# A change to a kernel

A Trainium2 kernel in raw Bass. Each change is traced through the code before it is run; then its result is given, and at the end why.

## The inputs

From the reference program:

~~~python
D_MODEL = 1024
BATCH = 1
SEQ = 512
DEPTH = 1
CONV_WIDTH = 512
CONV_KERNEL = 31
N_HEADS = 8
QK_NOPE_DIM = 64
QK_ROPE_DIM = 32
V_HEAD_DIM = 64
Q_LORA_RANK = 384
KV_LORA_RANK = 256
ROPE_THETA = 10000.0
Q_BLOCK = 128
QK_HEAD_DIM = QK_NOPE_DIM + QK_ROPE_DIM
MLA_WIDTH = N_HEADS * V_HEAD_DIM
D_FF = 2816
FFN_KERNEL = 3
N_BRANCHES = 2
NORM_EPS = 1e-6
IN_SPLITS = (2 * CONV_WIDTH, Q_LORA_RANK, KV_LORA_RANK, QK_ROPE_DIM, N_BRANCHES * D_MODEL)
D_IN = 2 * CONV_WIDTH + Q_LORA_RANK + KV_LORA_RANK + QK_ROPE_DIM + N_BRANCHES * D_MODEL
ATT_HEADS = 8
ATT_HEAD_DIM = 128
KV_LATENT = 256
IDX_HEADS = 8
IDX_DIM = 64
TOPK_MAX = 256
ATT_SCALE = ATT_HEAD_DIM ** -0.5
INDEX_SCALE = (IDX_HEADS ** -0.5) * (IDX_DIM ** -0.5)
DN_HEADS = 8
DN_DK = 128
DN_DV = 128
CONV_WIDTH_2 = 4
CHUNK = 64
N_GROUPS = 4
EXPERTS_PER_GROUP = 8
N_EXPERTS = N_GROUPS * EXPERTS_PER_GROUP
EXPERT_TOPK = 2
EXPERT_FF = 512
MOE_BLOCK = 128
LN_EPS = 1e-5
RMS_EPS = 1e-6
N_IN = sum(COL_SIZES)
def setup_inputs(seed=0):
    out = dict(first_inputs(seed))
    for name, value in second_inputs(seed + 1).items():
        if name != "x":
            out[name + "_2"] = value
    return out
def setup_inputs(seed=0):
    import zlib
    import numpy as np
    out = dict(_drawn_inputs(seed))
    spreads = {}
    factors = {'norm1_g': 4.662,
     'conv_dw_b': 3.056,
     'conv_ln_g': 4.217,
     'conv_ln_b': 4.872,
     'b_conv_out': 3.364,
     'q_norm_g': 8.0,
     'kv_norm_g': 8.0,
     'norm2_g': 3.224,
     'ffn_dw_b': 3.06,
     'b_ada_2': 3.941,
     'kv_norm_g_2': 8.0,
     'dn_norm_g_2': 26.552}
    for name, (base, spread) in spreads.items():
        noise = np.random.default_rng([zlib.crc32(name.encode()), seed]).standard_normal(out[name].shape)
        drawn = base * np.exp(spread * noise) if base else spread * noise
        out[name] = jnp.asarray(drawn.astype(out[name].dtype))
    for name, factor in factors.items():
        out[name] = (out[name] * factor).astype(out[name].dtype)
    return out
~~~

## The kernel

This version passes the check below. Parts that the changes do not touch are left out, as marked.

~~~python
from contextlib import ExitStack
import numpy as np
import concourse.bass as bass
from concourse import mybir
ACT = mybir.ActivationFunctionType
ALU = mybir.AluOpType
AX = mybir.AxisListType
F32 = mybir.dt.float32
I32 = mybir.dt.int32
BF16 = mybir.dt.bfloat16
U32 = mybir.dt.uint32
P = 128
S = 512
TT = S // P
D = 1024
DT = D // P
CW, CK = 512, 31
CT = CW // P
# ... lines 19 to 21 left out
FF = 2816
FT = FF // P
RING = 4
CHUNK = 16
PART = 32
BANKS = 8
SUM_SLOTS = 7
# ... lines 29 to 37 stand in the diff
        self.jobs = []
        self.number = {}
        self.banks = {}
        self.held = {}
        self.holder = [None] * BANKS
        self.claimed = [0] * BANKS
        self.claims = 0
        self.pair_at = []
        self.pair_of = {}
        self.rotation(range(BANKS))
        self.emptied = {}
        self.count = {"act": 0, "dve": 0}
        self.first = {}
        self.last_user = {}
    def weights(self, blocks):
        at = len(self.blocks)
# ... lines 54 to 58 left out
    def rotation(self, plain, pairs=()):
        self.plain = sorted(plain, key=lambda b: self.claimed[b])
        self.twins = sorted(pairs, key=lambda b: self.claimed[b])
# ... lines 62 to 67 left out
    def pair(self, first, second, blocks, between=lambda: None):
        self.align(CHUNK)
        at = self.weights(blocks[0] + blocks[1])
        bank = self.twins[0]
        self.twins = self.twins[1:] + [bank]
        for j, (name, i, engine) in enumerate((first, second)):
            self.pair_of[name, i] = len(self.pair_at)
            self.job(name, i, engine, shared=(at, CHUNK), bank=bank + j)
            if j == 0:
                between()
        self.pair_at.append(at)
    def job(self, name, i, engine, blocks=None, shared=None, bank=None):
        if bank is None:
            bank = self.plain[0]
            self.plain = self.plain[1:] + [bank]
        self.claim(name, i, bank)
        n = len(self.jobs)
        self.jobs.append((name, i, engine))
        self.number[name, i] = n
        self.count[engine] += 1
        self.emptied[name, i] = (engine, self.count[engine])
        if blocks is not None:
            at, many = self.weights(blocks), len(blocks)
        elif shared is not None:
            at, many = shared
        else:
            return
        self.first[name, i] = at
        for c in range(at // CHUNK, (at + many - 1) // CHUNK + 1):
            self.last_user[c] = n
def column_blocks(weight, rows, cols):
    return [(weight, k, cols) for k in range(rows // P)]
def span(a, n=P):
    return ("cols", a, n)
# ... lines 102 to 108 left out
def plan_first(p):
    kr = 2 * CW + QR + KVR
    g0 = kr + ROPE
    p.job("ss1", 0, "act")
    for t in range(CT):
        p.job("cgate", t, "act", column_blocks("w_in", D, span(CW + t * P)))
        p.job("cval", t, "dve", column_blocks("w_in", D, span(t * P)))
    for t in range(QR // P):
        p.job("qc", t, "act", column_blocks("w_in", D, span(2 * CW + t * P)))
    for t in range(KVR // P):
        p.job("kvc", t, "act", column_blocks("w_in", D, span(2 * CW + QR + t * P)))
    p.job("ssq", 0, "act")
    p.job("kr", 0, "dve", column_blocks("w_in", D, ("rope", None, kr)))
    p.job("sskv", 0, "act")
    for h in range(H1):
        base = h * (NOPE + ROPE)
        p.job("uq", h, "dve", column_blocks("w_uq", QR, ("rope", base, base + NOPE)))
    for i in range(H1 // 2):
        p.job("uk", i, "act", column_blocks("w_ukv", KVR, ("pair", 2 * i * P, (2 * i + 1) * P)))
# ... lines 128 to 131 left out
    n = H1 * TT
    for i in range(n + 2):
        if i < n:
            p.job("sc", i, "act")
        if 1 <= i <= n:
            p.job("pt", i - 1, "act" if i % 2 else "dve")
        if i >= 2:
# ... lines 139 to 156 stand in the diff
    p.rotation((6, 7), (0, 2, 4))
    for t in range(1, FT):
        p.pair(("fg", t, "dve"), ("fu", t, "dve"),
               [column_blocks("w_ffn_up", D, span(at + t * P)) for at in (0, FF)])
    p.rotation(range(BANKS))
    for t in range(DT):
        p.job("fd", t, "dve", column_blocks("w_ffn_down", FF, span(t * P)))
# ... lines 164 to 188 left out
        for j, at in enumerate((C_WI, C_A, C_B)):
# ... lines 190 to 195 left out
def experts_array(inputs):
    gate, up = inputs["w_gate_2"][0], inputs["w_up_2"][0]
# ... lines 198 to 214 left out
    at = 0
# ... lines 216 to 228 left out
        at, n = VECS[name]
# ... lines 230 to 250 left out
class Core:
    def __init__(self, nc, ctx, plan, args):
# ... lines 253 to 261 left out
        self.arena = self.sb("arena", [P, ARENA])
# ... lines 263 to 266 left out
        rows = nc.dram_tensor("expert_rows", [NB * SLOTS, D], F32, kind="Internal").ap()
# ... lines 268 to 276 left out
    def sem(self, name):
        if name not in self.sems:
            self.sems[name] = self.ctx.enter_context(self.nc.semaphore(name))
        return self.sems[name]
    def vec(self, name, i=0):
        at = VECS[name][0] + i
        return self.vecs[:, at:at + 1]
    def view(self, at, *shape):
        n = int(np.prod(shape))
        assert at + n <= ARENA, (at, n)
        v = self.arena[:, at:at + n]
        if len(shape) == 2:
            return v.rearrange("p (a b) -> p a b", a=shape[0])
        if len(shape) == 3:
            return v.rearrange("p (a b c) -> p a b c", a=shape[0], b=shape[1])
        return v
    def bank(self, name, i):
        return self.ps[:, self.plan.banks[name, i], :]
# ... lines 295 to 298 left out
    def finished(self, name, i):
        return self.sem("job_done"), self.plan.number[name, i] + 1
    def put_away(self, name, i):
        who, value = self.plan.emptied[name, i]
        return self.sem("emptied_" + who), value
# ... lines 304 to 306 left out
    def weight(self, at, n=1):
# ... lines 308 to 315 left out
    def mixed(self, at=None):
        v = self.ring[:, 3 * PART * P:4 * PART * P] if at is None else self.arena[:, at:at + PART * P]
        return v.rearrange("p (j k s) -> p j k s", j=4, k=4)
    def emptied(self, who, name, i):
        self.given[who] += 1
        assert self.plan.emptied[name, i] == (who, self.given[who]), (name, i, who)
        return self.sem("emptied_" + who)
ARENA = 34936 + 64
X_, H_, BIG_ = 0, 4096, 8192
U_ = BIG_ + FT * S
CV_ = U_ + CT * (S + CK - 1)
C_ = CV_ + CT * S
SQ_ = C_ + 3072
RS_ = SQ_ + 4 * S
TAB_ = RS_ + S
TMP_ = TAB_ + S
O_ = TMP_ + 6 * S
# ... lines 333 to 335 left out
G1_ = BIG_ + 4096
# ... lines 337 to 344 left out
def weight_sums(c, v, n):
    at = c.plan.pair_at[n]
    w11, w12, w21, w22 = (c.weight(at + 4 * j, 4) for j in range(4))
    s1, s2, s4 = (c.summed(n, j) for j in range(3))
    v.wait_ge(*c.landed(at))
    if n >= 2:
        v.wait_ge(c.sem("pair_second"), n - 1)
    v.tensor_tensor(s1, w21, w22, ALU.add)
    v.drain()
    v.tensor_tensor(s2, s1, w11, ALU.subtract)
    v.tensor_tensor(w21, w11, w21, ALU.subtract)
    v.drain()
    v.tensor_tensor(s4, w12, s2, ALU.subtract).then_inc(c.sem("weight_sums"), 1)
def moving_sums(c, v, rows, mixed):
    b11, b12, b21, b22 = (rows[:, 4 * k:4 * k + 4, s * HALF_S:(s + 1) * HALF_S] for k in range(2) for s in range(2))
    t1, t2, t3, t4 = (mixed[:, j] for j in range(4))
    v.tensor_tensor(t1, b12, b11, ALU.subtract).then_inc(c.sem("moving_sums"), 1)
    v.tensor_tensor(t3, b22, b12, ALU.subtract).then_inc(c.sem("moving_sums"), 1)
    v.drain()
    v.tensor_tensor(t2, b22, t1, ALU.subtract).then_inc(c.sem("moving_sums"), 1)
    v.drain()
    v.tensor_tensor(t4, b21, t2, ALU.subtract).then_inc(c.sem("moving_sums"), 1)
class Halves:
    def __init__(self, c, first, second, rows, mixed, sums):
        self.c, self.first, self.second = c, first, second
        self.n = c.plan.pair_of[first]
        self.at = c.plan.pair_at[self.n]
        self.rows, self.mixed, self.sums = rows, mixed, sums
        a, b = c.bank(*first), c.bank(*second)
        self.c11, self.c12 = a[:, 0:HALF_S], a[:, HALF_S:S]
        self.c21, self.c22 = b[:, 0:HALF_S], b[:, HALF_S:S]
def pair_product(pe, out, weights, moving, first=False):
# ... lines 377 to 380 left out
def pair_opens(c, pe, h, fresh):
# ... lines 382 to 389 left out
    pe.wait_ge(c.sem("weight_sums"), h.n + 1)
    pe.wait_ge(c.sem("moving_sums"), h.sums + 1)
    pair_product(pe, h.c12, c.summed(h.n, 0), h.mixed[:, 0]).then_inc(c.sem("pair_opened"), 1)
def pair_second(c, pe, h):
    pe.wait_ge(c.sem("pair_seeded"), h.n + 1)
    pe.wait_ge(c.sem("moving_sums"), h.sums + 3)
    pair_product(pe, h.c22, c.summed(h.n, 1), h.mixed[:, 1])
    pair_product(pe, h.c11, c.weight(h.at + 4, 4), h.rows[:, 4:8, 0:HALF_S]).then_inc(c.sem("pair_second"), 1)
def pair_third(c, pe, h):
    pe.wait_ge(c.sem("pair_upper"), h.n + 1)
    pair_product(pe, h.c22, c.weight(h.at + 8, 4), h.mixed[:, 2]).then_inc(c.sem("pair_third"), 1)
    pair_product(pe, h.c12, c.summed(h.n, 2), h.rows[:, 4:8, HALF_S:S]).then_inc(c.sem("job_done"), 1)
def pair_closes(c, pe, h):
    pe.wait_ge(c.sem("pair_lower"), h.n + 1)
    pe.wait_ge(c.sem("moving_sums"), h.sums + 4)
    pair_product(pe, h.c21, c.weight(h.at + 12, 4), h.mixed[:, 3]).then_inc(c.sem("job_done"), 1)
def pairs_pe(c, pe, pairs, fresh=3, closed=lambda j: None):
    pair_opens(c, pe, pairs[0], fresh > 0)
    for j, h in enumerate(pairs):
        pair_second(c, pe, h)
        if j:
            pair_closes(c, pe, pairs[j - 1])
            closed(j - 1)
        if j + 1 < len(pairs):
            pair_opens(c, pe, pairs[j + 1], j + 1 < fresh)
        pair_third(c, pe, h)
# ... lines 416 to 422 stand in the diff
    a.activation(c.aside(h.n), h.c12, ACT.Copy).then_inc(c.sem("pair_seeded"), 1)
def pair_upper(c, v, h):
    v.wait_ge(c.sem("pair_second"), h.n + 1)
    v.tensor_tensor(h.c12, h.c22, c.aside(h.n), ALU.add).then_inc(c.sem("pair_upper"), 1)
def pair_lower(c, v, h):
    v.wait_ge(c.sem("pair_third"), h.n + 1)
    v.tensor_copy(h.c21, h.c22)
    v.tensor_tensor(h.c22, h.c22, c.aside(h.n), ALU.add).then_inc(c.sem("pair_lower"), 1)
def first_pe(c, pe):
    x, h = c.view(X_, DT, S), c.view(H_, DT, S)
    qn, kvn = c.view(C_, 3, S), c.view(C_ + 3 * S, 2, S)
    qT, kT, v = c.view(BIG_, H1, S), c.view(BIG_ + 4096, H1, S), c.view(BIG_ + 8192, TT, S)
# ... lines 435 to 437 left out
    cv, mg, act = c.view(CV_, CT, S), c.view(BIG_, DT, S), c.view(BIG_, FT, S)
    sq_used = c.sem("squares_used")
    squares = [0, 0]
    def gemm(name, i, rhs, tiles, ready=None, since=0):
        if c.reused(name, i):
            pe.wait_ge(*c.bank_free(name, i))
        bank, at = c.bank(name, i), c.plan.first[name, i]
        for k in range(tiles):
            if k == 0 or (at + k) % CHUNK == 0:
                pe.wait_ge(*c.landed(at + k))
            if ready:
                pe.wait_ge(c.sem(ready), since + k + 1)
            m = pe.matmul(bank, c.weight(at + k), rhs(k), start=k == 0, stop=k == tiles - 1)
        m.then_inc(c.sem("job_done"), 1)
    def column_sum(name, k, tiles):
        if k == 0 and c.reused(name, 0):
            pe.wait_ge(*c.bank_free(name, 0))
        squares[0] += 1
        pe.wait_ge(c.sem("squares"), squares[0])
        m = pe.matmul(c.bank(name, 0), c.ones[:, :], sq[:, k % 4, :], start=k == 0, stop=k == tiles - 1)
        m.then_inc(c.sem("job_done") if k == tiles - 1 else sq_used, 1)
# ... lines 459 to 481 left out
    for t in range(TT):
        pe.wait_ge(*c.bank_free("v", t))
        bank = c.bank("v", t)
        pe.wait_ge(*c.landed(c.plan.first["v", t]))
# ... lines 486 to 515 left out
                m = pe.matmul(bank[:, 0:VD], probT[:, j % 2, k, :], v[:, k, hd * VD:(hd + 1) * VD],
                              start=k == 0, stop=k == TT - 1)
            m.then_inc(c.sem("job_done"), 1)
    for t in range(TT):
        pe.wait_ge(*c.bank_free("ot", t))
        bank = c.bank("ot", t)
        pe.wait_ge(*c.put_away("pv", n - TT + t))
# ... lines 523 to 532 stand in the diff
            bank = c.bank("cmean", 0)
            pe.wait_ge(c.sem("conv"), CT)
# ... lines 535 to 549 stand in the diff
    gemm("fu", 0, lambda k: h[:, k, :], DT, ready="h2", since=DT)
    pairs_pe(c, pe, up_pairs(c))
    for t in range(DT):
        gemm("fd", t, lambda k: act[:, k, :], FT, ready=None if t else "act")
        if t >= 2:
            column_sum("ssf", t - 2, DT)
    for k in (DT - 2, DT - 1):
        column_sum("ssf", k, DT)
def first_act(c, a):
    x, h = c.view(X_, DT, S), c.view(H_, DT, S)
    qc, kvc, kr = c.view(C_, 3, S), c.view(C_ + 3 * S, 2, S), c.view(C_ + 5 * S, S)
    qT, kT, v = c.view(BIG_, H1, S), c.view(BIG_ + 4096, H1, S), c.view(BIG_ + 8192, TT, S)
    sq, tmp, rstd = c.view(SQ_, 4, S), c.view(TMP_, 6, S), c.view(RS_, S)
    prob, probT = c.view(TMP_, 2, S), c.view(TMP_ + 2 * S, 2, S)
    o, oT, cv = c.view(O_, TT, S), c.view(C_, TT, S), c.view(CV_, CT, S)
# ... lines 565 to 567 left out
    def squares(source, tiles, before=lambda k: None, tables=False):
        for k in range(tiles):
            if tables and k == tiles - 1:
                a.activation(nmax[:, 3:4], eps, ACT.Sqrt)
            before(k)
            if k >= 4:
                used[0] += 1
                a.wait_ge(c.sem("squares_used"), used[0])
            a.activation(sq[:, k % 4, :], source(k), ACT.Square).then_inc(c.sem("squares"), 1)
        used[0] += tiles - 1 - max(tiles - 4, 0)
    def root(name, width, out=None):
        a.wait_ge(*c.finished(name, 0))
        bank = c.bank(name, 0)
        a.activation(rstd if out is None else out, bank, ACT.Sqrt, bias=eps, scale=1.0 / width) \
            .then_inc(c.emptied("act", name, 0), 1)
# ... lines 583 to 589 left out
    for t in range(CT):
# ... lines 591 to 593 left out
        bank = c.bank("cgate", t)
        if t >= 2:
            a.wait_ge(*c.put_away("cval", t - 2))
        a.activation(tmp[:, t % 2, :], bank, ACT.Sigmoid).then_inc(c.emptied("act", "cgate", t), 1)
    for t in range(3):
        a.wait_ge(*c.finished("qc", t))
        bank = c.bank("qc", t)
        a.activation(sq[:, t, :], bank, ACT.Square).then_inc(c.sem("squares"), 1)
        a.activation(qc[:, t, :], bank, ACT.Copy).then_inc(c.emptied("act", "qc", t), 1)
    used[0] += 2
    a.wait_ge(c.sem("h1"), 2 * DT)
    for t in range(2):
        a.wait_ge(*c.finished("kvc", t))
        bank = c.bank("kvc", t)
        a.activation(kvc[:, t, :], bank, ACT.Copy).then_inc(c.emptied("act", "kvc", t), 1)
    root("ssq", QR)
    a.drain()
    for t in range(2):
        a.activation(sq[:, t, :], kvc[:, t, :], ACT.Square).then_inc(c.sem("squares"), 1)
# ... lines 613 to 616 left out
        bank = c.bank("uq", i)
        a.activation(qT[0:NOPE, i, :], bank[0:NOPE], ACT.Copy, scale=(NOPE + ROPE) ** -0.5) \
            .then_inc(c.sem("q_plain"), 1)
    for i in range(H1 // 2):
        a.wait_ge(*c.finished("uk", i))
        bank = c.bank("uk", i)
        a.activation(kT[0:NOPE, 2 * i, :], bank[0:64], ACT.Copy)
        a.activation(kT[0:NOPE, 2 * i + 1, :], bank[64:P], ACT.Copy).then_inc(c.emptied("act", "uk", i), 1)
    for t in range(TT):
        a.wait_ge(*c.finished("v", t))
        bank = c.bank("v", t)
        a.activation(v[:, t, :], bank, ACT.Copy).then_inc(c.emptied("act", "v", t), 1)
# ... lines 629 to 632 left out
    for i in range(n + 1):
        if i < n:
# ... lines 635 to 639 left out
            a.activation(prob[:, i % 2, :], bank, ACT.Exp, bias=nmax[:, i % 4:i % 4 + 1],
                         accum_out=rsum[:, i % 4:i % 4 + 1]).then_inc(c.emptied("act", "sc", i), 1)
        if i >= 1 and i % 2:
            j = i - 1
            a.wait_ge(*c.finished("pt", j))
            bank = c.bank("pt", j)
            if j >= 2:
                a.wait_ge(*c.finished("pv", j - 2))
            a.activation(probT[:, j % 2, :], bank, ACT.Copy).then_inc(c.emptied("act", "pt", j), 1)
    for t in range(TT):
        a.wait_ge(*c.finished("ot", t))
# ... lines 651 to 679 stand in the diff
        f = t if name == "fg" else t + FT
        a.wait_ge(*c.finished(name, t))
        if t == 0 and name == "fg":
            a.wait_ge(c.sem("rescaled"), 2)
        if t >= 2:
            a.wait_ge(c.sem("act"), t - 1)
        w = VECS["ffn_dw_w"][0] + 3 * f
        a.activation(tmp[:, 2 * (t % 2) + f // FT, :], c.bank(name, t), ACT.Identity, bias=c.vec("ffn_dw_b", f),
                     scale=c.vecs[:, w + 1:w + 2]).then_inc(c.sem("middle_tap"), 1)
    def gate_silu(t):
        a.wait_ge(*c.put_away("fg", t))
        a.activation(tmp[:, 2 * (t % 2), :], tmp[:, 2 * (t % 2), :], ACT.Silu).then_inc(c.sem("gate_silu"), 1)
    ups = up_pairs(c)
    pair_seeds(c, a, ups[0])
    middle_tap("fg", 0)
    for t in range(1, FT):
        middle_tap("fu", t - 1)
        gate_silu(t - 1)
        if t + 1 < FT:
            pair_seeds(c, a, ups[t])
        middle_tap("fg", t)
    middle_tap("fu", FT - 1)
    gate_silu(FT - 1)
    squares(lambda k: x[:, k, :], DT, lambda k: a.wait_ge(*c.put_away("fd", k)), True)
    a.wait_ge(c.sem("h2"), 2 * DT)
    root("ssf", D)
def first_dve(c, v):
# ... lines 707 to 709 left out
    u, cv = c.view(U_, CT, S + CK - 1), c.view(CV_, CT, S)
    tmp, rstd, tab = c.view(TMP_, 6, S), c.view(RS_, S), c.view(TAB_, S)
    rstd_kv = c.view(TMP_ + 2 * S, S)
    probT, o = c.view(TMP_ + 2 * S, 2, S), c.view(O_, TT, S)
    mg, act = c.view(BIG_, DT, S), c.view(BIG_, FT, S)
# ... lines 715 to 724 left out
    v.tensor_scalar(ang, turns, c.vec("freq")[64:P], None, ALU.mult)
    v.drain()
    v.tensor_scalar(turns, ang, 1.0 / TWO_PI, c.vec("turn")[64:P], ALU.mult, ALU.add)
# ... lines 728 to 735 left out
    v.tensor_scalar(ang, ang, c.vec("phase")[64:P], float(np.float32(3.1415925)), ALU.add, ALU.min)
# ... lines 737 to 741 left out
    v.wait_ge(c.sem("x"), 32)
    for k in range(DT):
        v.tensor_scalar(c.view(HG_, DT, S)[:, k, :], x[:, k, :], c.vec("norm1_g", k), None, ALU.mult) \
            .then_inc(c.sem("h1"), 1)
    v.wait_ge(*c.put_away("ss1", 0))
    v.reciprocal(rstd, rstd)
# ... lines 748 to 753 stand in the diff
        bank = c.bank("cval", t)
        v.wait_ge(*c.put_away("cgate", t))
        v.tensor_tensor(u[:, t, HPAD:HPAD + S], bank, tmp[:, t % 2, :], ALU.mult) \
            .then_inc(c.emptied("dve", "cval", t), 1)
    v.drain()
    def conv_taps():
        for j in range(CK):
            for t in range(CT):
                w = VECS["conv_dw_w"][0] + t * CK + j
                w = c.vecs[:, w:w + 1]
                if j == 0:
                    v.tensor_scalar(cv[:, t, :], u[:, t, 0:S], w, c.vec("conv_dw_b", t), ALU.mult, ALU.add)
                else:
                    m = v.scalar_tensor_tensor(cv[:, t, :], u[:, t, j:j + S], w, cv[:, t, :], ALU.mult, ALU.add)
# ... lines 768 to 771 left out
    taps = conv_taps()
    def rotate(bank, out, scale):
        v.scalar_tensor_tensor(out[64:96], bank[64:96], scale, tab[64:96], ALU.mult, ALU.mult)
        m = v.scalar_tensor_tensor(tmp[64:96, 5, :], bank[96:P], scale, tab[96:P], ALU.mult, ALU.mult)
        return m
    for _ in range(12):
        next(taps)
# ... lines 779 to 784 left out
    bank = c.bank("kr", 0)
    rotate(bank, kr, 1.0).then_inc(c.emptied("dve", "kr", 0), 1)
    v.drain()
    v.tensor_tensor(kr[64:96], kr[64:96], tmp[64:96, 5, :], ALU.add).then_inc(c.sem("kr_turned"), 1)
# ... lines 789 to 792 left out
    for i in range(H1):
        v.wait_ge(*c.finished("uq", i))
        bank = c.bank("uq", i)
# ... lines 796 to 798 left out
        v.tensor_tensor(qT[64:96, i, :], qT[64:96, i, :], tmp[64:96, 5, :], ALU.add) \
            .then_inc(c.emptied("dve", "uq", i), 1)
        v.drain()
    for _ in range(4):
        next(taps)
    n = H1 * TT
    for i in range(n + 2):
# ... lines 806 to 816 left out
        if i >= 2:
            j = i - 2
            hd, t = j // TT, j % TT
            v.wait_ge(*c.put_away("sc", j))
            v.reciprocal(rinv[:, j % 4:j % 4 + 1], rsum[:, j % 4:j % 4 + 1])
            v.drain()
            v.wait_ge(*c.finished("pv", j))
# ... lines 824 to 847 stand in the diff
        v.wait_ge(*c.put_away("g1", t))
        v.scalar_tensor_tensor(tmp[:, 4, :], bank, c.vec("b_conv_out", t), c.view(G1_, DT, S)[:, t, :], ALU.add, ALU.mult)
# ... lines 850 to 868 stand in the diff
    v.wait_ge(*c.finished("fg", 0))
    rows_times_root(h, x, "norm2_g", DT, "h2", rstd)
    v.drain()
    moving_sums(c, v, h, c.mixed())
    rescale("fg")
    def outer_taps(name, t):
        j = 0 if name == "fg" else 1
        w = VECS["ffn_dw_w"][0] + 3 * (t + j * FT)
        out = tmp[:, 2 * (t % 2) + j, :]
        v.wait_ge(*c.finished(name, t))
        bank = c.bank(name, t)
        v.wait_ge(c.sem("middle_tap"), 2 * t + j + 1)
        v.scalar_tensor_tensor(out[:, 1:S], bank[:, 0:S - 1], c.vecs[:, w:w + 1], out[:, 1:S], ALU.mult, ALU.add)
        v.drain()
        v.scalar_tensor_tensor(out[:, 0:S - 1], bank[:, 1:S], c.vecs[:, w + 2:w + 3], out[:, 0:S - 1],
                               ALU.mult, ALU.add).then_inc(c.emptied("dve", name, t), 1)
    def gated(t):
        v.drain()
# ... lines 887 to 893 stand in the diff
            for _ in ada:
                pass
    outer_taps("fg", 0)
    for t in range(1, FT):
        pair_upper(c, v, ups[t - 1])
        outer_taps("fu", t - 1)
        gated(t - 1)
        pair_lower(c, v, ups[t - 1])
        outer_taps("fg", t)
        if t + 2 < FT:
            weight_sums(c, v, ups[t + 1].n)
    outer_taps("fu", FT - 1)
    gated(FT - 1)
    for t in range(DT):
        v.wait_ge(*c.finished("fd", t))
        bank = c.bank("fd", t)
# ... lines 910 to 957 left out
BLK = 32
# ... lines 959 to 979 left out
def plan_second(p):
# ... lines 981 to 1046 left out
        pair, ahead = (2 * t, 2 * t + 1), (2 * t + 2, 2 * t + 3)
# ... lines 1048 to 1073 left out
    wo = p.weights([("w_out_2", k, span(j * P)) for k in range(DT) for j in range(DT)])
# ... lines 1075 to 1092 left out
Q_, K_, V_, BA_ = B0, B0 + 4096, B0 + 8192, B0 + 12288
# ... lines 1094 to 1116 left out
def sums(c, pe, name, tiles, source, counted, squares, used=True):
    pe.wait_ge(*c.bank_free(name[0], name[1]))
    bank = c.bank(name[0], name[1])
    for k in range(tiles):
        squares[0] += 1
        pe.wait_ge(c.sem(counted), squares[0])
        m = pe.matmul(bank, c.ones[:, :], source(k), start=k == 0, stop=k == tiles - 1)
        m.then_inc(c.sem("job_done") if k == tiles - 1 else c.sem("squares2_used"), 1)
def second_pe(c, pe):
# ... lines 1126 to 1132 left out
    squares = [0]
    def gemm(name, i, rhs, tiles, ready=None):
        if c.reused(name, i):
            pe.wait_ge(*c.bank_free(name, i))
        bank, at = c.bank(name, i), c.plan.first[name, i]
        for k in range(tiles):
            if k == 0 or (at + k) % CHUNK == 0:
                pe.wait_ge(*c.landed(at + k))
            if ready:
                pe.wait_ge(c.sem(ready), k + 1)
            m = pe.matmul(bank, c.weight(at + k), rhs(k), start=k == 0, stop=k == tiles - 1)
        m.then_inc(c.sem("job_done"), 1)
# ... lines 1145 to 1157 left out
    for t in range(TT):
        pe.wait_ge(*c.bank_free("sm", t))
        bank = c.bank("sm", t)
        pe.wait_ge(*c.landed(c.plan.first["sm", t]))
# ... lines 1162 to 1173 left out
        bank = c.bank("is", i)
# ... lines 1175 to 1182 left out
    for i in range(2 * TT):
        f, t = i // TT, i % TT
        pe.wait_ge(*c.bank_free("vh", i))
        bank = c.bank("vh", i)
        pe.wait_ge(*c.landed(c.plan.first["vh", i]))
# ... lines 1188 to 1247 left out
        bank = c.bank(name, b)
# ... lines 1249 to 1259 left out
    for i, t in enumerate(DC_ORDER):
        gemm("dc", t, lambda k: h[:, k, :], DT)
        if 2 <= i < 18:
# ... lines 1263 to 1266 left out
            pe.wait_ge(c.sem("squares2"), squares[0])
# ... lines 1268 to 1312 left out
        pair, ahead = (2 * t, 2 * t + 1), (2 * t + 2, 2 * t + 3)
# ... lines 1314 to 1341 left out
    mg = c.view(V_, DT, S)
# ... lines 1343 to 1348 left out
    pairs_pe(c, pe, mix_pairs(c, SECOND_SUMS), closed=turn_o)
# ... lines 1350 to 1354 left out
        bank, at = c.bank("wo2", i), c.plan.first["wo2", i]
# ... lines 1356 to 1372 left out
        bank, turned = c.bank("rt", t), h3_turned(c, t)
# ... lines 1374 to 1401 left out
def second_act(c, a):
# ... lines 1403 to 1409 left out
    sem = c.sem
    def put(name, i, out, func=ACT.Copy, cols=512, **kw):
        a.wait_ge(*c.finished(name, i))
        bank = c.bank(name, i)
        a.activation(out, bank[:, 0:cols], func, **kw).then_inc(c.emptied("act", name, i), 1)
    a.wait_ge(c.sem("mod"), 1)
    for k in range(DT):
        a.wait_ge(c.sem("final_scaled"), k + 1)
        a.activation(h[:, k, :], h[:, k, :], ACT.Identity, bias=c.mod[:, k:k + 1]).then_inc(sem("h"), 1)
# ... lines 1419 to 1421 left out
        put(name, 0, out, ACT.Identity, bias=sm[:, KB2_S + j:KB2_S + j + 1])
    for t in range(1, 4):
        put("qi", t, qi[:, t, :])
    for t in range(TT):
        a.wait_ge(*c.finished("sm", t))
        bank = c.bank("sm", t)
# ... lines 1428 to 1431 left out
        a.activation(tokens(sm, BETA_S)[:, t, :], bank[:, 16:24], ACT.Sigmoid).then_inc(c.emptied("act", "sm", t), 1)
    for t in range(2):
        a.wait_ge(*c.finished("ck", t))
        bank = c.bank("ck", t)
        a.activation(sq[:, t, :], bank, ACT.Square).then_inc(sem("squares2"), 1)
        a.activation(ck[:, t, :], bank, ACT.Copy).then_inc(c.emptied("act", "ck", t), 1)
# ... lines 1438 to 1445 left out
    tmp, nal = sm[:, TMP_S:TMP_S + 32], sm[:, NALOG_S:NALOG_S + 32]
# ... lines 1447 to 1460 left out
    for i in range(n + 2):
# ... lines 1462 to 1477 left out
        if i >= 2 and (i - 2) % HA == HA - 1:
            t = (i - 2) // HA
            for f in range(2):
                a.wait_ge(*c.finished("y2", 2 * t + f))
                bank = c.bank("y2", 2 * t + f)
                a.activation(yT[:, 4 * f:4 * f + 4, t * P:(t + 1) * P], bank.rearrange("p (j q) -> p j q", j=4),
                             ACT.Copy).then_inc(c.emptied("act", "y2", 2 * t + f), 1)
# ... lines 1485 to 1487 left out
    def decay_exps(b):
# ... lines 1489 to 1492 left out
        a.activation(lower, lower, ACT.Exp, scale=-1.0).then_inc(sem("decay_exps"), 1)
    def compact(b):
# ... lines 1495 to 1497 left out
        for r in range(0, P, BLK):
            last = a.activation(out[r:r + BLK, 4 * b:4 * b + 4, :], m[r:r + BLK, :, r:r + BLK], ACT.Copy)
        last.then_inc(sem("compacted"), 1)
    def expand(b):
# ... lines 1502 to 1504 left out
        for at, of in ((Y0_, YC_), (X0_, XC_)):
            out = c.view(at + 512 * (b % 2), 4, P)
            blocks = c.view(of, BLK, 32).rearrange("p s h -> p h s")
            for r in range(0, P, BLK):
                last = a.activation(out[r:r + BLK, :, r:r + BLK], blocks[r:r + BLK, 4 * b:4 * b + 4, :], ACT.Copy)
        last.then_inc(sem("expanded"), 1)
    a.wait_ge(*c.put_away("o2", n - 1))
    for i, t in enumerate(DC_ORDER):
        a.wait_ge(*c.finished("dc", t))
        bank = c.bank("dc", t)
# ... lines 1515 to 1520 left out
        a.activation(qkv[:, t, :], bank, ACT.Copy, scale=c.vecs[:, w + 3:w + 4]).then_inc(sem("last_tap"), 1)
        a.wait_ge(*c.put_away("dc", t))
        a.activation(qkv[:, t, :], qkv[:, t, :], ACT.Silu).then_inc(sem("qkv_silu"), 1)
# ... lines 1524 to 1559 left out
    for t in range(TT):
        pair, ahead = (2 * t, 2 * t + 1), (2 * t + 2, 2 * t + 3)
        for b in pair:
            a.wait_ge(*c.finished("vn", b))
            bank = c.bank("vn", b)
            g0 = 4 * (b % 2)
            a.activation(c.view(V_, DH, S)[:, g0:g0 + 4, t * P:(t + 1) * P], bank.rearrange("p (j q) -> p j q", j=4),
                         ACT.Copy).then_inc(c.emptied("act", "vn", b), 1)
# ... lines 1568 to 1572 left out
        for b in pair:
            a.wait_ge(*c.finished("o", b))
            bank = c.bank("o", b)
            g0 = 4 * (b % 2)
# ... lines 1577 to 1587 left out
    outs = {"z": zt, "ga": c.view(V_, DT, S), "gd": c.view(BA_ + 4096, DT, S)}
# ... lines 1589 to 1602 left out
    def root(t):
        a.wait_ge(c.sem("var_known"), t + 1)
        a.activation(sm[:, ROOT_S + t:ROOT_S + t + 1], sm[:, MV_S + 2 * t + 1:MV_S + 2 * t + 2], ACT.Sqrt,
                     bias=c.cons[:, 1:2]).then_inc(sem("rooted"), 1)
# ... lines 1607 to 1622 left out
def second_dve(c, v):
# ... lines 1624 to 1628 left out
    sm, sem = c.small, c.sem
# ... lines 1630 to 1633 left out
    araw, tmp, tmp2 = sm[:, ARAW_S:ARAW_S + 32], sm[:, TMP_S:TMP_S + 32], sm[:, TMP2_S:TMP2_S + 32]
# ... lines 1635 to 1638 left out
    v.tensor_tensor(tmp, tmp, araw, ALU.max).then_inc(sem("powers"), 1)
# ... lines 1640 to 1664 left out
    for _ in range(TOPK // 8):
# ... lines 1666 to 1717 left out
    cum, last = sm[:, CUM_S:CUM_S + 32], sm[:, LAST_S:LAST_S + 32]
    def per_head(table, b):
        g0 = 4 * (b % 2)
        return tokens(sm, table)[:, b // 2, g0:g0 + 4].unsqueeze(2).to_broadcast([P, 4, P])
    def per_token(table, b, j):
        at = table + 8 * (b // 2) + 4 * (b % 2) + j
# ... lines 1724 to 1728 left out
    def part(rows, b):
        g0 = 4 * (b % 2)
# ... lines 1731 to 1733 left out
        bank = c.bank("gb", b)
# ... lines 1735 to 1743 left out
        bank = c.bank("kk", b)
# ... lines 1745 to 1751 left out
        bank = c.bank("qk", b)
# ... lines 1753 to 1779 left out
    for i, t in enumerate(DC_ORDER):
# ... lines 1781 to 1785 left out
        bank = c.bank("dc", t)
# ... lines 1787 to 1794 left out
        if i == 4:
            v.wait_ge(*c.put_away("G", 0))
            v.tensor_tensor(sm[:, ET_S:ET_S + 32], last, cum, ALU.subtract).then_inc(sem("powers"), 1)
# ... lines 1798 to 1821 left out
    for _ in steps:
# ... lines 1823 to 1848 left out
        pair, ahead = (2 * t, 2 * t + 1), (2 * t + 2, 2 * t + 3)
# ... lines 1850 to 1886 left out
    mg, gate = c.view(V_, DT, S), c.view(BA_ + 4096, DT, S)
    def scale_o(b):
        t, g0 = b // 2, 4 * (b % 2)
        qs = q[:, g0:g0 + 4, t * P:(t + 1) * P]
        v.tensor_tensor(qs, qs, per_head(SO_S, b), ALU.mult).then_inc(sem("o_scaled"), 1)
    def turned_o(b):
        t, g0 = b // 2, 4 * (b % 2)
# ... lines 1894 to 1898 left out
    def gated(key):
        name, t = key
        if name == "ba":
            v.wait_ge(*c.put_away("ga", t))
            v.wait_ge(*c.finished("ba", t))
            v.tensor_tensor(mg[:, t, :], c.bank("ba", t), mg[:, t, :], ALU.mult).then_inc(c.emptied("dve", "ba", t), 1)
        if name == "bd":
# ... lines 1906 to 1909 left out
            v.tensor_tensor(mg[:, t, :], mg[:, t, :], gate[:, t, :], ALU.add).then_inc(c.emptied("dve", "bd", t), 1)
# ... lines 1911 to 2037 left out
        for at, cmp, ch, st in ((A5_ + 512 * (n % 2), ALU.is_gt, 1, -1), (QK_ + 512 * b, ALU.is_ge, -1, 1)):
# ... lines 2039 to 2047 left out
    for row, at in enumerate((GATE1_, GS_, BS_)):
# ... lines 2049 to 2057 left out
    for row, at in ((4, AG_), (5, AB_)):
        g.dma_start(c.view(at, D), c.mod_rows[row:row + 1, :].to_broadcast([P, D])).then_inc(c.sem("residual_rows"), 16)
ADA_ = U_
MOD_TILES = 6 * D // P
def modulation(c, v):
# ... lines 2063 to 2065 left out
    for i in range(MOD_TILES):
        v.wait_ge(c.sem(f"ada{i % 4}"), 16 * (i // 4 + 1))
# ... lines 2068 to 2072 left out
    at, n = VECS["b_ada_2"]
# ... lines 2074 to 2078 left out
    at = VECS["ln_g_2"][0]
# ... lines 2080 to 2090 left out
    at, n = VECS["norm_f_g"]
    v.tensor_tensor(c.cons[:, 4:4 + DT], c.mod[:, 8:16], c.vecs[:, at:at + n], ALU.mult).then_inc(c.sem("mod"), 1)
    v.drain()
def modulation_act(c, a):
    row = c.view(ADA_, D)
    a.wait_ge(c.sem("condition_in"), 16)
    a.activation(row, row, ACT.Silu).then_inc(c.sem("condition"), 1)
def modulation_pool(c, g):
    g.dma_start(c.view(ADA_, D), c.args["c"].to_broadcast([P, D])).then_inc(c.sem("condition_in"), 16)
    for i in range(MOD_TILES):
        if i >= 4:
            g.wait_ge(c.sem("ada_used"), i - 3)
        g.dma_start(c.view(ADA_ + (2 + i % 4) * D, D), c.args["w_adaT"][i]).then_inc(c.sem(f"ada{i % 4}"), 16)
# ... lines 2104 to 2110 left out
GATE_S, DEST_S, BLK_S = 484, 492, 500
LASTG_S = 264
# ... lines 2113 to 2115 left out
def route_dve(c, v):
# ... lines 2117 to 2157 left out
    v.tensor_tensor(ex[:, 16:20], m2, m1, ALU.subtract).then_inc(c.sem("route_exp"), 1)
    for at, o in ((RT_OH1, o1), (RT_OH2, o2)):
# ... lines 2160 to 2165 left out
    bank = c.bank("rank", 0)
# ... lines 2167 to 2197 left out
    gates = c.small[:, GATE_S:GATE_S + 8].rearrange("p (k t) -> p k t", k=2)
# ... lines 2199 to 2206 left out
    last = c.small[:, LASTG_S:LASTG_S + TT * LAST].rearrange("p (t e) -> p t e", t=TT)
    for k, at in enumerate((RT_OH1, RT_OH2)):
# ... lines 2209 to 2267 left out
LAST = 2
# ... lines 2269 to 2280 left out
def expert_products(c, pe, n, b, xsT, landed, last, turned=None, half=None):
# ... lines 2282 to 2294 left out
    m.then_inc(last, 1)
def expert_down(c, pe, n, b, hT, last):
# ... lines 2297 to 2302 left out
    m.then_inc(last, 1)
def expert_turn(c, pe, source, bank, n, last):
    for k in range(n):
        m = pe.transpose(c.ps[:, bank, k * P:(k + 1) * P], source[:, k * P:(k + 1) * P], c.ident[:, :])
    m.then_inc(last, 1)
# ... lines 2308 to 2325 left out
def load_expert(c, sp, n, part):
    sp.dma_start(expert_place(c, n, part), c.args["experts"][n, part]).then_inc(c.sem(f"expert{part}_{n % 3}"), 16)
# ... lines 2328 to 2372 left out
def experts_pe(c, pe):
# ... lines 2374 to 2427 left out
    for n in range(NE):
        if n >= 2:
            pe.wait_ge(c.sem("hidden"), n - 1)
        expert_products(c, pe, n, n % 2, turned_view(c, n % 4),
                        lambda part: (c.sem(f"expert{part}_{n % 3}"), 16 * (n // 3 + 1)), c.sem("gate_up_done"),
# ... lines 2433 to 2450 left out
def experts_act(c, a):
    def rows(p, side):
# ... lines 2453 to 2455 left out
        bank = c.ps[:, T_BANK + side, :].rearrange("p (k e s) -> p k e s", k=4, e=2)
        for e in range(2):
            a.activation(turned_view(c, (2 * p + e) % 4)[:, :, side * SLOTS:(side + 1) * SLOTS], bank[:, :, e, :],
                         ACT.Copy).then_inc(c.sem("rows_copied"), 1)
    def body(i):
# ... lines 2461 to 2465 left out
        a.activation(c.view(SG_, HALF), c.ps[:, GU_BANK, 0:HALF], ACT.Silu).then_inc(c.sem("over_silu"), 1)
# ... lines 2467 to 2479 left out
    for e in range(LAST):
        a.wait_ge(c.sem("turned"), e + 1)
        a.activation(c.view(GT_ + 512 * e, 512), c.ps[:, T_BANK + e, :], ACT.Copy).then_inc(c.sem("turned_copied"), 1)
# ... lines 2483 to 2526 left out
def last_slots(c, v):
    here = c.small[:, HERE_S:HERE_S + TT * NE].rearrange("p (t e) -> p t e", t=TT)
    gate = c.small[:, LASTG_S:LASTG_S + TT * LAST].rearrange("p (t e) -> p t e", t=TT)
# ... lines 2530 to 2549 left out
def early_sum(c, v, t):
    gates = c.small[:, GATE_S:GATE_S + 8].rearrange("p (k t) -> p k t", k=2)
# ... lines 2552 to 2597 left out
def final_act(c, a):
    fin = c.small[:, FIN_S:FIN_S + 20]
    a.activation(fin[:, 8:9], c.cons[:, 1:2], ACT.Sqrt)
    for t in range(TT):
# ... lines 2602 to 2604 left out
        a.activation(z, sum_bank(c, t), ACT.Copy, accum_out=fin[:, 12 + t:13 + t])
        a.drain()
        a.activation(fin[:, t:t + 1], fin[:, 12 + t:13 + t], ACT.Copy, scale=-1.0 / D).then_inc(c.sem("mean_known"), 1)
# ... lines 2608 to 2623 left out
        v.scalar_tensor_tensor(z, y1, fin[:, 16 + t:17 + t], lnb, ALU.mult, ALU.add).then_inc(c.sem("finished"), 1)
def final_pool(c, g):
    for t in range(TT):
        for k, at in enumerate((Y0_ROWS, Y1_ROWS)):
# ... lines 2628 to 2634 left out
    for at, name in ((LNG_, "ln_g_row"), (LNB_, "ln_b_row")):
        sp.dma_start(c.view(at, D), c.args[name].to_broadcast([P, D])).then_inc(c.sem("norm_rows"), 16)
    for t in range(TT):
        sp.wait_ge(c.sem("finished"), t + 1)
        sp.dma_start(c.args["out"][t * P:(t + 1) * P, :], c.view(Z_ + t * D, D)).then_inc(c.sem("stored"), 16)
    sp.wait_ge(c.sem("stored"), 16 * TT)
def constants_pool(c, g):
    g.memset(c.cons[:, 0:1], EPS)
    g.memset(c.view(U_, CT * (S + CK - 1)), 0.0).then_inc(c.sem("pads"), 1)
# ... lines 2644 to 2647 left out
def program(nc, plan, args):
    with ExitStack() as ctx:
# ... lines 2650 to 2652 left out
        def _(pe):
# ... lines 2654 to 2657 left out
        def _(act):
# ... lines 2659 to 2663 left out
        def _(dve):
# ... lines 2665 to 2671 left out
        def _(pool):
            constants_pool(c, pool)
            first_pool(c, pool)
            pool.wait_ge(*c.put_away("co", DT - 1))
# ... lines 2676 to 2681 left out
        def _(sp):
# ... lines 2683 to 2724 left out
~~~

## The check

Each version is built for the chip and then run in the instruction-level simulator with its race detector on. The run must end, and the outputs must be finite and agree with the reference within bounds. A version can fail by a data race, a semaphore race, a deadlock, NaN or inf, wrong values, a read of memory that it has not written, or a refusal by the build. The simulator fills memory that was never written with NaN and refuses most reads of bytes that still belong to an earlier tile.

## Change 1, to the kernel above

~~~diff
--- before.py
+++ after.py
@@ -29,9 +29,10 @@
 HALF_S = S // 2
 EPS = 1e-6
 TWO_PI = 2.0 * np.pi
-MEAN_AT = 3
-SECOND_SUMS = 4
-EARLY_MOD = 2
+MEAN_AT, VAR_AT = 1, 4
+GATE_SUMS, OUT_SUMS, UP_SUMS, SECOND_SUMS = 0, 4, 8, 12
+TAP_ROUNDS = 2
+EARLY_MOD = 3
 class Plan:
     def __init__(self):
         self.blocks = []
@@ -139,18 +140,22 @@
             p.job("pv", i - 2, "dve")
     for t in range(TT):
         p.job("ot", t, "act")
+    p.rotation((6, 7), (0, 2, 4))
     for t in range(DT):
-        p.job("g1", t, "act", column_blocks("w_in", D, span(g0 + t * P)))
-        p.job("g2", t, "act", column_blocks("w_in", D, span(g0 + D + t * P)))
+        p.pair(("g1", t, "act"), ("g2", t, "act"), [column_blocks("w_in", D, span(at + t * P)) for at in (g0, g0 + D)])
+    p.rotation(range(BANKS))
+    for t in range(DT):
         p.job("mo", t, "dve", column_blocks("w_mla_out", H1 * VD, span(t * P)))
         if t == MEAN_AT:
             p.job("cmean", 0, "act")
-        if t == MEAN_AT + 1:
+        if t == VAR_AT:
             p.job("cvar", 0, "act")
     for t in range(DT):
         p.job("co", t, "dve", column_blocks("w_conv_out", CW, span(t * P)))
-    for t in range(DT):
-        p.job("wo", t, "dve", column_blocks("w_out", D, span(t * P)))
+    p.rotation((6, 7), (0, 2, 4))
+    for t in range(0, DT, 2):
+        p.pair(("wo", t, "dve"), ("wo", t + 1, "dve"), [column_blocks("w_out", D, span(i * P)) for i in (t, t + 1)])
+    p.rotation(range(BANKS))
     p.job("ss2", 0, "act")
     p.job("fg", 0, "dve", column_blocks("w_ffn_up", D, span(0)))
     p.job("fu", 0, "dve", column_blocks("w_ffn_up", D, span(FF)))
@@ -416,7 +421,11 @@
     pair_closes(c, pe, pairs[-1])
     closed(len(pairs) - 1)
 def up_pairs(c):
-    return [Halves(c, ("fg", t), ("fu", t), c.view(H_, DT, S), c.mixed(), 0) for t in range(1, FT)]
+    return [Halves(c, ("fg", t), ("fu", t), c.view(H_, DT, S), c.mixed(), UP_SUMS) for t in range(1, FT)]
+def gate_pairs(c):
+    return [Halves(c, ("g1", t), ("g2", t), c.view(H_, DT, S), c.mixed(), GATE_SUMS) for t in range(DT)]
+def out_pairs(c):
+    return [Halves(c, ("wo", t), ("wo", t + 1), c.view(BIG_, DT, S), c.mixed(), OUT_SUMS) for t in range(0, DT, 2)]
 def pair_seeds(c, a, h):
     a.wait_ge(c.sem("pair_opened"), h.n + 1)
     a.activation(h.c22, h.c11, ACT.Copy)
@@ -523,10 +532,9 @@
         for j in range(TT):
             m = pe.transpose(bank[:, j * P:(j + 1) * P], o[:, t, j * P:(j + 1) * P], c.ident[:, :])
         m.then_inc(c.sem("job_done"), 1)
+    pairs_pe(c, pe, gate_pairs(c))
+    pe.wait_ge(*c.put_away("ot", TT - 1))
     for t in range(DT):
-        gemm("g1", t, lambda k: h[:, k, :], DT)
-        gemm("g2", t, lambda k: h[:, k, :], DT)
-        pe.wait_ge(*c.put_away("ot", TT - 1))
         gemm("mo", t, lambda k: oT[:, k, :], TT)
         if t == MEAN_AT:
             pe.wait_ge(*c.bank_free("cmean", 0))
@@ -535,15 +543,16 @@
             for k in range(CT):
                 m = pe.matmul(bank, c.ones[:, :], cv[:, k, :], start=k == 0, stop=k == CT - 1)
             m.then_inc(c.sem("job_done"), 1)
-        if t == MEAN_AT + 1:
+        if t == VAR_AT:
             column_sums("cvar", CT)
     for t in range(DT):
         gemm("co", t, lambda k: cv[:, k, :], CT, ready=None if t else "cn")
-    pe.wait_ge(*c.put_away("co", DT - 1))
-    for t in range(DT):
-        gemm("wo", t, lambda k: mg[:, k, :], DT)
-        if t >= 2:
-            column_sum("ss2", t - 2, DT)
+    def wo_squares(j):
+        for t in (2 * j - 2, 2 * j - 1):
+            if t >= 0:
+                column_sum("ss2", t, DT)
+    pe.wait_ge(*c.put_away("co", TT - 1))
+    pairs_pe(c, pe, out_pairs(c), 0, wo_squares)
     for k in (DT - 2, DT - 1):
         column_sum("ss2", k, DT)
     gemm("fg", 0, lambda k: h[:, k, :], DT, ready="h2")
@@ -651,29 +660,38 @@
         bank = c.bank("ot", t)
         a.activation(oT[:, :, t * P:(t + 1) * P], bank.rearrange("p (j q) -> p j q", j=TT), ACT.Copy) \
             .then_inc(c.emptied("act", "ot", t), 1)
-    for t in range(DT):
-        a.wait_ge(*c.finished("g1", t))
-        bank = c.bank("g1", t)
-        a.activation(c.view(G1_, DT, S)[:, t, :], bank, ACT.Sigmoid).then_inc(c.emptied("act", "g1", t), 1)
-        a.wait_ge(*c.finished("g2", t))
-        bank = c.bank("g2", t)
-        if t >= 2:
-            a.wait_ge(*c.put_away("mo", t - 2))
-        a.activation(tmp[:, 2 + t % 2, :], bank, ACT.Sigmoid).then_inc(c.emptied("act", "g2", t), 1)
-        if t == MEAN_AT:
-            a.wait_ge(*c.finished("cmean", 0))
-            bank = c.bank("cmean", 0)
-            a.activation(tmp[:, 4, :], bank, ACT.Copy, scale=1.0 / CW).then_inc(c.emptied("act", "cmean", 0), 1)
-            squares(lambda k: cv[:, k, :], CT, lambda k: a.wait_ge(c.sem("centred"), k + 1))
-        if t == MEAN_AT + 1:
-            root("cvar", CW)
-        if t == MEAN_AT + 2:
-            for k in range(CT):
-                a.wait_ge(c.sem("scaled"), k + 1)
-                a.activation(cv[:, k, :], cv[:, k, :], ACT.Silu, bias=c.vec("conv_ln_b", k), scale=c.vec("conv_ln_g", k)) \
-                    .then_inc(c.sem("cn"), 1)
+    mg = c.view(BIG_, DT, S)
+    def gate(key):
+        name, t = key
+        out = c.view(G1_, DT, S) if name == "g1" else mg
+        a.wait_ge(*c.finished(name, t))
+        a.activation(out[:, t, :], c.bank(name, t), ACT.Sigmoid).then_inc(c.emptied("act", name, t), 1)
+    gates = gate_pairs(c)
+    pair_seeds(c, a, gates[0])
+    for j, p in enumerate(gates):
+        if j:
+            gate(gates[j - 1].second)
+        if j + 1 < len(gates):
+            pair_seeds(c, a, gates[j + 1])
+        gate(p.first)
+    gate(gates[-1].second)
+    a.wait_ge(*c.finished("cmean", 0))
+    a.activation(tmp[:, 4, :], c.bank("cmean", 0), ACT.Copy, scale=1.0 / CW).then_inc(c.emptied("act", "cmean", 0), 1)
+    squares(lambda k: cv[:, k, :], CT, lambda k: a.wait_ge(c.sem("centred"), k + 1))
+    root("cvar", CW)
+    for k in range(CT):
+        a.wait_ge(c.sem("scaled"), k + 1)
+        a.activation(cv[:, k, :], cv[:, k, :], ACT.Silu, bias=c.vec("conv_ln_b", k), scale=c.vec("conv_ln_g", k)) \
+            .then_inc(c.sem("cn"), 1)
+    outs = out_pairs(c)
+    pair_seeds(c, a, outs[0])
+    pair_seeds(c, a, outs[1])
     modulation_act(c, a)
-    squares(lambda k: x[:, k, :], DT, lambda k: a.wait_ge(*c.put_away("wo", k)), True)
+    def output_tile(k):
+        if k in (2, 4):
+            pair_seeds(c, a, outs[k // 2 + 1])
+        a.wait_ge(*c.put_away("wo", k))
+    squares(lambda k: x[:, k, :], DT, output_tile, True)
     a.wait_ge(c.sem("scaled"), CT)
     root("ss2", D)
     def middle_tap(name, t):
@@ -748,6 +766,7 @@
     v.drain()
     rows_times_root(h, x, "norm1_g", DT, "h1", rstd)
     rescale("cgate")
+    moving_sums(c, v, h, c.mixed())
     v.wait_ge(c.sem("pads"), 1)
     for t in range(CT):
         v.wait_ge(*c.finished("cval", t))
@@ -824,24 +843,33 @@
             bank = c.bank("pv", j)
             v.tensor_scalar(o[:, t, hd * VD:(hd + 1) * VD], bank[:, 0:VD], rinv[:, j % 4:j % 4 + 1], None, ALU.mult) \
                 .then_inc(c.emptied("dve", "pv", j), 1)
-    v.wait_ge(*c.put_away("ot", TT - 1))
+    gates = gate_pairs(c)
+    weight_sums(c, v, gates[0].n)
+    weight_sums(c, v, gates[1].n)
+    for j, p in enumerate(gates):
+        pair_upper(c, v, p)
+        pair_lower(c, v, p)
+        if j + 2 < len(gates):
+            weight_sums(c, v, gates[j + 2].n)
+        for _ in range(TAP_ROUNDS):
+            next(taps, None)
     for t in range(DT):
         v.wait_ge(*c.finished("mo", t))
         bank = c.bank("mo", t)
         v.wait_ge(*c.put_away("g2", t))
-        v.tensor_tensor(mg[:, t, :], bank, tmp[:, 2 + t % 2, :], ALU.mult).then_inc(c.emptied("dve", "mo", t), 1)
-        for _ in range(5):
-            next(taps, None)
+        v.tensor_tensor(mg[:, t, :], bank, mg[:, t, :], ALU.mult).then_inc(c.emptied("dve", "mo", t), 1)
         if t == MEAN_AT:
             v.wait_ge(*c.put_away("cmean", 0))
             for k in range(CT):
                 v.tensor_tensor(cv[:, k, :], cv[:, k, :], tmp[:, 4, :], ALU.subtract).then_inc(c.sem("centred"), 1)
-        if t == MEAN_AT + 1:
+        if t == VAR_AT:
             v.wait_ge(*c.put_away("cvar", 0))
             v.reciprocal(rstd, rstd)
             v.drain()
             for k in range(CT):
                 v.tensor_tensor(cv[:, k, :], cv[:, k, :], rstd, ALU.mult).then_inc(c.sem("scaled"), 1)
+    outs = out_pairs(c)
+    t1, t2, t3, t4 = (c.mixed()[:, i] for i in range(4))
     for t in range(DT):
         v.wait_ge(*c.finished("co", t))
         bank = c.bank("co", t)
@@ -850,19 +878,47 @@
         v.drain()
         v.tensor_tensor(mg[:, t, :], mg[:, t, :], tmp[:, 4, :], ALU.add).then_inc(c.emptied("dve", "co", t), 1)
         v.drain()
+        k = t % 4
+        last = k == 3
+        left, right = mg[:, t, 0:HALF_S], mg[:, t, HALF_S:S]
+        if t < 4:
+            m = v.tensor_tensor(t1[:, k, :], right, left, ALU.subtract)
+            if last:
+                m.then_inc(c.sem("moving_sums"), 1)
+        else:
+            m = v.tensor_tensor(t3[:, k, :], right, mg[:, k, HALF_S:S], ALU.subtract)
+            if last:
+                m.then_inc(c.sem("moving_sums"), 1)
+            m = v.tensor_tensor(t2[:, k, :], right, t1[:, k, :], ALU.subtract)
+            if last:
+                m.then_inc(c.sem("moving_sums"), 1)
+            v.drain()
+            m = v.tensor_tensor(t4[:, k, :], left, t2[:, k, :], ALU.subtract)
+            if last:
+                m.then_inc(c.sem("moving_sums"), 1)
+        if t in (1, 3):
+            weight_sums(c, v, outs[t // 2].n)
     ups = up_pairs(c)
     ada = modulation(c, v)
-    for t in range(DT):
+    def output_tile(t):
         v.wait_ge(*c.finished("wo", t))
-        bank = c.bank("wo", t)
-        v.tensor_tensor(x[:, t, :], x[:, t, :], bank, ALU.add).then_inc(c.emptied("dve", "wo", t), 1)
+        v.tensor_tensor(x[:, t, :], x[:, t, :], c.bank("wo", t), ALU.add).then_inc(c.emptied("dve", "wo", t), 1)
         v.drain()
         v.tensor_scalar(h[:, t, :], x[:, t, :], c.vec("norm2_g", t), None, ALU.mult).then_inc(c.sem("h2"), 1)
-        if 1 <= t < 6:
-            for _ in range(EARLY_MOD):
-                next(ada)
-        if t >= 6:
-            weight_sums(c, v, ups[t - 6].n)
+    for j, p in enumerate(outs):
+        pair_upper(c, v, p)
+        if j:
+            output_tile(2 * j - 1)
+        pair_lower(c, v, p)
+        output_tile(2 * j)
+        if j + 2 < len(outs):
+            weight_sums(c, v, outs[j + 2].n)
+        if j == 3:
+            weight_sums(c, v, ups[0].n)
+        for _ in range(EARLY_MOD if 1 <= j < 3 else 0):
+            next(ada)
+    output_tile(DT - 1)
+    weight_sums(c, v, ups[1].n)
     v.wait_ge(*c.put_away("ss2", 0))
     v.reciprocal(rstd, rstd)
     v.drain()
@@ -887,7 +943,7 @@
         v.wait_ge(c.sem("gate_silu"), t + 1)
         v.tensor_tensor(act[:, t, :], tmp[:, 2 * (t % 2), :], tmp[:, 2 * (t % 2) + 1, :], ALU.mult) \
             .then_inc(c.sem("act"), 1)
-        late = MOD_TILES - 5 * EARLY_MOD
+        late = MOD_TILES - 2 * EARLY_MOD
         for _ in range(min(late, late * (t + 1) // (FT - 3)) - min(late, late * t // (FT - 3))):
             next(ada)
         if t == FT - 3:
~~~

### Trace

1. Hunks in diff order.
 - Constants: `MEAN_AT, VAR_AT = 1, 4`; offsets 0, 4, 8, 12 on `moving_sums`; `TAP_ROUNDS = 2`; `EARLY_MOD = 3`.
 - `plan_first`: `g1/g2` and `wo` become pairs on twins 0, 2, 4; `mo` gets its own loop.
 - `gate_pairs`, `out_pairs`: views of H_ and BIG_, shared `c.mixed()`.
 - `first_pe`: pair products, `wo_squares`, and the wait on `co` changes from DT-1 to TT-1.
 - `first_act`: seeds, gates to G1_ and BIG_, norm after the gates, seeds inside `squares`.
 - `first_dve`: early `moving_sums`, weight sums, taps, inline sums of `mg`, `output_tile`, modulation counts.

2. Job order for gates. Planned: g1 0, g2 0, g1 1, and so on. `pairs_pe` runs open0, second0, open1, third0 (g1 0), second1, close0 (g2 0), open2, third1 (g1 1). The last close gives g2 7. ACT empties g1 0, then g2 0, then g1 1, so `emptied` matches its assertion. The order of `job_done` agrees with the plan.

3. `moving_sums` values. Gates give 1 to 4. In the `co` loop t=3 gives 5 (t1); t=7 gives 6 (t3), 7 (t2), 8 (t4). `pair_opens` waits for 5 and reads mixed 0, `pair_second` waits for 7 and reads mixed 1, and `pair_closes` waits for 8. Later groups start at 8 and 12, as the constants say. Each increment sits on the k=3 write, after the others on the same queue. t4 reads t2 behind `v.drain()`; t2 reads the t1 of four iterations earlier, with drains between.

4. Does any early write land in live memory? `mixed()` without an address is ring columns from 3*32*128 to 4*32*128. Four chunks of 16 blocks of weights amount to two parts, and seven sum slots of four blocks fit the third. The exact addressing is left out, but those sizes leave the fourth part free. The `co` writes of t1 follow `finished("co", 0)`, which comes after all gate products on PE, so the old sums are no longer read.

5. Are `pair` banks free for `wo`? During the gates 6 and 7 are unclaimed, so they come first afterwards. Eight pairs over twins a, b, c end on b, which gives the order 6, 7, c, c+1, a, a+1, b, b+1. The next 18 jobs are 8 `mo`, `cmean`, `cvar` and 8 `co`; `co` 0 to 7 fall on c, c+1, a, a+1, b, b+1, 6, 7. Out pair 0 is on c (`co` 0, 1), pair 1 on a (`co` 2, 3), pair 2 on b (`co` 4, 5).
 `put_away("co", TT - 1)` covers the first two pairs. Pair 2 opens after `pair_second`, which needs `moving_sums` 7, hence `co` 7. Pair 3 reuses c after column sums whose squares need `wo` 0 and 1 put away. The shortened wait also covers rows 0 to 3, which the opening products read; rows 4 to 7 are read after value 7. This place is ordered.

6. Written bits. The seeds are ACT writes, and the Trainium skill's PSUM page says such writes leave the bits alone, so a product adds only where a matmul set them. `co` fills whole banks before the out pairs, so `fresh` 0 leaves bits set.
 For gates the preceding tenants include `pv`, whose matmul starts on 64 columns and clears the rest of its bank's bits. With 33 jobs ahead of attention (taking four for `v`) and plain cycling, the last three `pv` sit in banks 5, 7 and 0, and bank 5 is the upper half of twin 4. Would the seed in c22 be overwritten? The call keeps `fresh=3`, one for each of the three twins. What `pair_opens` does under `fresh` is left out; bank waits are needed at every pair, so a flag true only at first use of each twin fits preparing the bank. No failure follows from printed lines.

7. Conv taps. Known rounds before the gates: 12 + 4 = 16; the gates add 8 * 2 = 16, total 32 against `CK` = 31, with `next(taps, None)` harmless past the end. The yield line is left out; at one per tap row it suffices. `cmean` waits for `conv`, raised by the last taps, which DVE issues before it waits for `mo`, so this does not hang. `centred` is behind `put_away("cmean", 0)`.

8. Order for `wo` squares and seeds. ACT seeds outs 0 and 1, then squares 0, 1, then seeds outs 2 at k=2. PE needs that seed at second2, after third1; squares 0 and 1 need `wo` 0 (third0) and 1 (close0), already issued. PE then closes 1, sums squares 0 and 1, and opens 3; its weight sums follow `output_tile(2)`, which needs third1. ACT seeds outs 3 at k=4 before its `squares_used` wait. Last trip: `closed(3)` sums 4, 5, and the loop behind takes 6, 7. No cycle is found.

9. Weights. Outs are pairs 8 to 11, ups start at 12. `weight_sums` for pair 8 waits for `pair_second` 7 and for pair 12 for 11, both issued earlier on PE. `mo` and `co` occupy two chunks each, so out chunk 0 reuses the first `mo` chunk and chunk 2 the first `co` chunk. All users precede it.

10. Modulation. j = 1, 2 take 3 each, so 6; `late` is 48 - 6 = 42. Its ACT half follows the seed of outs 1, which needs only second0 before open1. Visible writes cause no stall.

11. New neighbours of `moving_sums(c, v, h, c.mixed())`. It follows `rows_times_root(h, ...)` and `rescale("cgate")`, with no printed drain, while the later use has one directly between. Is h read stale? The VectorE page requires a semaphore or an intervening op for such a read. t1 reads rows 0 to 3, with four row writes and `rescale` in between; t3 reads rows 4 to 7 after `rescale` and t1. Whether `rescale` drains is left out. On the chip the distance is enough; the race detector's view cannot be settled here.

12. Removed DVE wait on `ot`: it guarded nothing DVE now writes early. Gate outputs overwrite qT and kT only after `finished("g1", 0)`, after all attention products on PE. `mo` still waits for `put_away("ot", TT - 1)`. In `co`, G1_ is read behind `put_away("g1", t)`.

13. Weighing: bank, count and queue checks close. The riskiest new access is the read of h in the early `moving_sums`, with `rescale` and t1 between it and the last row write; next is the gate seed in bank 5, which rests on `fresh`. Neither gives a failure from printed lines, so a pass is forecast with reserve.

Verdict before the run: it passes the check (chance of passing: 69 in 100).

### Result

The version failed with a data race.

~~~text
RaceCondition: Single-core race (core 0)
READ(arena) without proper synchronization with prior op WRITE(arena) which is DVE instruction #20, but this READ is only synchronized with DVE instructions through #19.
Prior Instruction I-9382 : DVE TensorScalarPtr out=[dt.float32@arena_set+4096:[[35000, 128], [1, 512]]] in=[dt.float32@arena_set:[[35000, 128], [1, 512]], dt.float32@vecs_set:[[515, 128], [1, 1]], dt.float32@arena_set+28792:[[35000, 128], [1, 512]]] op0=AluOpType.mult reverse0=False op1=AluOpType.mult reverse1=False apply_transpose=False is_tensor_scalar_addr=False is_scalar_tensor_tensor=True is_tensor_tensor_scan=False negate_second_output=False  update:S[h1]++1
Current Instruction I-9392 : DVE TensorTensor out=[dt.float32@ring_set+12288:[[16384, 128], [1, 1024]]] in=[dt.float32@arena_set+4352:[[35000, 128], [512, 4], [1, 256]], dt.float32@arena_set+4096:[[35000, 128], [512, 4], [1, 256]]] op=AluOpType.subtract  update:S[moving_sums]++1
~~~

## Trying a fix

Step 11 found this read but trusted distance. I-9382 writes row 0 of `h` (arena 4096, times `rstd` at 28792); I-9392 is `t1` (ring 12288), reading 4352 and 4096. The early `moving_sums` needs a drain directly before it, covering every row.

~~~diff
--- before.py
+++ after.py
@@ -767,4 +767,5 @@
     rows_times_root(h, x, "norm1_g", DT, "h1", rstd)
     rescale("cgate")
+    v.drain()
     moving_sums(c, v, h, c.mixed())
     v.wait_ge(c.sem("pads"), 1)
~~~

The drain completes all eight row writes of `h` before `t1` and `t3` read them, as at the later call. The sums inlined in the `co` loop already have drains. No semaphore count, bank or slot changes, and a drain waits on no other engine. What remains is a second fault behind the first: the gate seeds under `fresh`, or the place of `aside`, both resting on left-out lines. A pass is likely. Chance of passing: 83 in 100.

The patched version passed the check.

The pass confirms that the ordering was the fault and that the gate seeds under `fresh` and the place of `aside`, which the forecast rested on left-out lines, fail nothing in the check; the patched version was not run on a chip. The patch cures the fault. No other printed place shows the same slip.

## Why change 1 failed

The deciding rule is the race detector's: program order on DVE alone does not order a read after a write. Before the change no printed DVE read of h followed these writes directly; at `fg` the same helpers have `v.drain()` between them, and the Trainium skill's PSUM page says a drain waits until the engine is idle.

On a chip harm is unlikely, by the intervening ops that step 11 weighs.

The trace in hindsight. Step 11 reached the right lines and then left them open. It weighed the missing drain by the VectorE page's measured distance, an intervening op. That speaks for the chip; the check is the race detector, which asks for an ordering event. Step 13 then forecast a pass although it called this the riskiest access, and the run refutes that forecast. The body of `rescale` is left out; that no drain in it ordered the read is shown by the message, which has the read synchronized only through DVE instruction #19, where I-9382 is #20.

The printed code pointed to the answer. At `fg` the sequence is `rows_times_root(...)`, `v.drain()`, `moving_sums(...)`, `rescale("fg")`, so `rows_times_root` is not trusted to end in a drain. `moving_sums` itself and `weight_sums` drain before dependent reads, `moving_sums` with another op already between. The new call had no such line of its own.

The doubt in step 6 about `fresh` and bank 5 is no second fault in the check: the patched version keeps that code unchanged and passes.

To carry over. When a read is put at a new place on DVE, in a helper or inline, find the drain or semaphore wait between it and the same engine's last writes of those bytes; intervening instructions may satisfy the chip measurements but did not satisfy this race detector.
